# A change to a kernel

A Trainium2 kernel in Tile. Each change is traced through the code before it is run; then its result is given, and at the end why.

## The inputs

From the reference program:

~~~python
D_MODEL = 1024
BATCH = 1
SEQ = 1024
DEPTH = 2
GRID_W = 64
CTX_LEN = 256
BRANCH = 256
MIX_WIDTH = 4 * BRANCH
CONV_K = 3
ATT_HEADS = 4
ATT_KV_HEADS = 2
HEAD_DIM = 64
ROPE_THETA = 10000.0
Q_BLOCK = 128
HG_HEADS = 4
HG_DK = BRANCH // HG_HEADS
HG_DV = BRANCH // HG_HEADS
HG_CHUNK = 64
FN_GROUPS = 4
FN_DIM = BRANCH // FN_GROUPS
EPS = 1e-6
IN_SPLITS = (256, 256, 256, 256,
             256, 128, 128, 256,
             256, 256, 256, 256, 256,
             256, 256)
IN_COLS = 3584
DEPTH_2 = 1
N_ATTN_HEADS = 16
QK_NOPE_DIM = 64
QK_ROPE_DIM = 32
V_HEAD_DIM = 64
Q_LORA_RANK = 384
KV_LORA_RANK = 256
ATTN_SCALE = (QK_NOPE_DIM + QK_ROPE_DIM) ** -0.5
N_SSD_HEADS = 16
SSD_HEAD_DIM = 64
SSD_GROUPS = 2
HEADS_PER_GROUP = N_SSD_HEADS // SSD_GROUPS
SSD_STATE = 128
SSD_CONV = 5
SSD_CHUNK = 128
D_INNER = N_SSD_HEADS * SSD_HEAD_DIM
GN = SSD_GROUPS * SSD_STATE
XBC_WIDTH = D_INNER + 2 * GN
ATTN_WIDTH = N_ATTN_HEADS * V_HEAD_DIM
D_FF = 2816
FFN_CONV = 3
def setup_inputs(seed=0):
    out = dict(first_inputs(seed))
    for name, value in second_inputs(seed + 1).items():
        if name != "x":
            out[name + "_2"] = value
    return out
def setup_inputs(seed=0):
    import zlib
    import numpy as np
    out = dict(_drawn_inputs(seed))
    spreads = {}
    factors = {'ctx': 8.0,
     'c_ctx': 6.066,
     'q_norm_g': 8.0,
     'k_norm_g': 8.0,
     'hgrn_lb': 5.538,
     'hgrn_norm_g': 3.657,
     'ctx_2': 3.024,
     'q_norm_2': 8.0,
     'ssd_conv_b_2': 5.704,
     'ssd_d_2': 7.409,
     'ffn_conv_b_2': 8.0}
    for name, (base, spread) in spreads.items():
        noise = np.random.default_rng([zlib.crc32(name.encode()), seed]).standard_normal(out[name].shape)
        drawn = base * np.exp(spread * noise) if base else spread * noise
        out[name] = __import__('jax').numpy.asarray(drawn.astype(out[name].dtype))
    for name, factor in factors.items():
        out[name] = (out[name] * factor).astype(out[name].dtype)
    return out
~~~

## The kernel

This version passes the check below. Parts that the changes do not touch are left out, as marked.

~~~python
from contextlib import ExitStack
from itertools import chain, cycle
import numpy as np
import concourse.bacc as bacc
import concourse.bass as bass
import concourse.tile as tile
from concourse import mybir
from concourse.bass_utils import run_bass_kernel_spmd
F32 = mybir.dt.float32
F32R = mybir.dt.float32r
I32 = mybir.dt.int32
U32 = mybir.dt.uint32
# ... lines 13 to 17 left out
P = 128
T = 1024
TC = 256
TA = T + TC
D = 1024
EPS = 1e-6
LAT = ((0, 512), (512, 512))
CTX = ((T, TC),)
ALL = LAT + CTX
HG_LEVELS = (1, 2, 4, 8, 16, 32, 64)
WTILE = 512
# ... lines 29 to 33 left out
IN2_TILES = ("cq0 cq1 cq2 ckv0 ckv1 kd0 B0 B1 C0 C1 xs0 xs1 xs2 xs3 xs4 xs5 xs6 xs7 z0 z1 z2 z3 z4 z5 z6 z7").split()
VEC = {}
def _vec_layout():
    at = 0
    for name, n in (("norm_g", 16), ("b_mod", 48), ("conv_w", 12), ("q_norm_g", 2), ("k_norm_g", 2), ("hgrn_lb", 8),
                    ("hgrn_norm_g", 4), ("final_g", 8), ("act", 32), ("b_mod_2", 48), ("mix_pre", 8), ("mix_post", 8),
# ... lines 40 to 46 left out
def f32(t):
    return t.bitcast(F32)
EB, EH, EL, LOG, TAIL, MX, LAG = 3, 3, 3, (), 2, 4, 1
NP = 2
MM = 0.213
GD, GX, HW, FO_WAIT = 0.4, 2, 5, 1.5
# ... lines 53 to 58 stand in the diff
ENG_L = lambda k: (k.V,)
SW = 8.0, 0.4, 1.2, 1.5, 2.0
HG_WAIT = 14.0, 1.0, 3.0, 2.0, 2.0, 3.0
class Kern:
    def __init__(self, tc, ctx):
        self.tc = tc
        self.nc = nc = tc.nc
        self.V, self.G, self.S, self.PE = nc.vector, nc.gpsimd, nc.scalar, nc.tensor
        self.const = ctx.enter_context(tc.tile_pool(name="const", bufs=1))
        self.tp = ctx.enter_context(tc.tile_pool(name="tp", bufs=2))
        self.dram = ctx.enter_context(tc.tile_pool(name="dr", bufs=1, space=DRAM))
        self.ps = ctx.enter_context(tc.tile_pool(name="ps", bufs=2, space=PSUM))
        self.flip = 0
        self.pending = None
        self.filler = iter(())
        self.calls = 0
        self.lane, self.owed = iter(()), 0.0
    def vec(self, name, i=0, n=None):
        a, m = VEC[name]
        return self.vecs[:, a + i:a + i + (m if n is None else n)]
    def setup(self, io):
        V, G, S = self.V, self.G, self.S
# ... lines 81 to 90 left out
        S.activation(act.rearrange("p a k -> p (a k)"), self.vec("act"), AF.Silu)
        self.act = []
        for b in range(2):
            t = self.const.tile([P, 8, 4], F32R, name=f"act{b}")
            for s in range(2):
                a = act[:, 2 * b + s, :].rearrange("p (k o) -> p k o", o=1)
                S.activation(t[:, :, s:s + 1], a, AF.Copy)
                V.tensor_tensor(t[:, :, 2 + s:3 + s], a, f32(t)[:, :, s:s + 1], op=ALU.subtract)
            self.act.append(t)
        self.qg = self.const.tile([P, 2], F32, name="qg")
        V.tensor_scalar(self.qg, self.vec("q_norm_g"), 0.125, None, op0=ALU.mult)
        a = VEC["ssd_conv_w"][0]
        self.ssd_half = self.const.tile([P, 72], F32, name="ssd_half")
# ... lines 104 to 110 stand in the diff
        self.nc.sync.dma_start(out=out, in_=in_)
    def psum(self, tag="mm", shape=(P, 512), bufs=None):
        bufs = bufs or {"mm": 3, "t": 3, "o": 2}[tag]
        return self.ps.tile(list(shape), F32, tag=tag, name=tag, bufs=bufs)
    def tmp(self, tag, shape=(P, 512), dt=F32, bufs=2):
        bufs = {"sp": 3, "acc": 1}.get(tag, bufs)
        return self.tp.tile(list(shape), dt, tag=tag, name=tag, bufs=bufs)
    def ctmp(self, pool, tag, shape, bufs):
        return pool.tile(list(shape), F32, tag=tag, name=tag, bufs=bufs)
    def xtile(self, pool, n, name):
        if n == TC:
            return pool.tile([P, TC], F32R, tag="xc", name=name, bufs=16)
        return pool.tile([P, 512], F32R, tag="xb", name=name, bufs=32)
    def held(self, pool, tag, n):
        return pool.tile([P, n], F32, tag=f"{tag}_{n}", name=tag, bufs=1 if n == TC else 2)
    def evac(self, out, in_, scale=None):
        self.flip ^= 1
        if self.flip:
            self.S.activation(out, in_, AF.Copy, scale=1.0 if scale is None else scale)
        elif scale is None:
            self.V.tensor_copy(out, in_)
        else:
            self.V.tensor_scalar(out, in_, scale, None, op0=ALU.mult)
    def fill(self, n):
        self.calls += 1
        return next(self.filler, 0.0) if n and self.calls % n == 0 else 0.0
# ... lines 137 to 143 stand in the diff
            self.owed = 0.0
    def weights(self, ap, n, width=P, subs=None, raws=None):
        out = []
        for a in range(0, n, WTILE):
            m = min(WTILE, n - a)
            raw = (raws or self.wp).tile([P, WTILE], F32, tag="wr", name="wr", bufs=14 if raws else 3)[:, :m]
            hi = self.wp.tile([P, WTILE], F32R, tag="wh", name="wh", bufs=6)[:, :m]
            lo = self.wp.tile([P, WTILE], F32R, tag="wl", name="wl", bufs=6)[:, :m]
            self.load(raw, ap[:, a:a + m])
            self.S.activation(hi, raw, AF.Copy)
            (next(subs) if subs else self.G).tensor_tensor(lo, raw, f32(hi), op=ALU.subtract)
            out += [(hi[:, k:k + width], lo[:, k:k + width]) for k in range(0, m, width)]
# ... lines 156 to 162 left out
    def rsqrt(self, v, n, tag="rs"):
        V = self.V
        i = self.tmp(tag + "i", (P, 32), I32)
# ... lines 166 to 168 left out
        for it in range(3):
            t = self.tmp(tag + "t", (P, 32))
            V.tensor_tensor(t[:, :n], y, y, op=ALU.mult)
            V.scalar_tensor_tensor(t[:, :n], t[:, :n], -0.5, v, op0=ALU.mult, op1=ALU.mult)
            z = self.tmp(tag + "y", (P, 32))
# ... lines 174 to 176 left out
    def rstd(self, sq, n, count, heads=1):
        s = self.psum("t")
        self.rstd_sum(s, sq, n, heads)
        return self.rstd_spread(self.rstd_root(s, n // P * heads, count), n, heads)
    def rstd_sum(self, s, sq, n, heads):
        ones = self.bd2 if heads == 2 else self.one
        for j in range(n // P):
            self.PE.matmul(s[:, j * heads:(j + 1) * heads], sq[:, j * P:(j + 1) * P], ones)
    def rstd_root(self, s, n, count):
        v = self.tmp("rsv", (P, 32))
        self.V.tensor_scalar(v[:, :n], s[:, :n], 1.0 / count, EPS, op0=ALU.mult, op1=ALU.add)
        return self.rsqrt(v[:, :n], n)
    def rstd_spread(self, r, n, heads):
        nt = n // P
        b = self.psum("t")
        if heads > 1:
            w = self.tmp("nt")
            self.V.tensor_scalar(w[:, :n].rearrange("p (h d) -> p h d", d=P // heads),
                                 r.rearrange("p (h o) -> p h o", o=1).to_broadcast([P, heads * nt, P // heads]),
                                 1.0, 0.0, op0=ALU.mult, op1=ALU.add)
        for j in range(nt):
            rj = w[:, j * P:(j + 1) * P] if heads > 1 else r[:, j:j + 1].to_broadcast([P, P])
            self.PE.transpose(b[:, j * P:(j + 1) * P], rj, self.ident)
        return b[:, :n]
    def split(self, hi, lo, x):
        self.S.activation(hi, x, AF.Copy)
        self.V.tensor_tensor(lo, x, f32(hi), op=ALU.subtract)
    def modulation(self, w, act, bias, tiles, out, subs=None, raws=None):
        V, PE = self.V, self.PE
        subs = subs or cycle((V,))
        for j in tiles:
            row = self.psum()[0:4]
            for c in range(4):
                parts = self.weights(w[j // 4, c], 1024, 512, subs, raws)
                for k in range(2):
                    for i in range(2):
                        PE.matmul(row, act[:, 2 * c + k, :], parts[k][i], start=c + k + i == 0, stop=c + k + i == 5)
            r = self.tmp("sp")[0:4]
            self.S.activation(r, row, AF.Copy)
            t = self.psum()
            for i in range(4):
                PE.transpose(t[:, 4 * i:4 * i + 4], r[:, i * P:(i + 1) * P], self.ident[0:4, 0:4])
            tv = t[:, :16].rearrange("p (i a) -> p i a", a=4)
            u = self.tmp("mu", (P, 4, 2))
            V.tensor_tensor(u, tv[:, :, 0:2],
                            bias[:, j:j + 4].rearrange("p (i o) -> p i o", o=1).to_broadcast([P, 4, 2]), op=ALU.add)
            V.tensor_tensor(out[:, j:j + 4], u, tv[:, :, 2:4], op=ALU.add)
            yield 24 * MM
    def gain(self, scale, g, name):
        out = self.const.tile([P, 8, 2], F32, name=name)
# ... lines 227 to 239 stand in the diff
    def norm_apply(self, tiles, n, r, gain, shift, hi, lo):
        for k, x in enumerate(tiles):
            t = self.tmp("nt")[:, :n]
            self.V.scalar_tensor_tensor(t, x, gain[k], r, op0=ALU.mult, op1=ALU.mult)
            if k in NA:
                self.S.activation(t, t, AF.Identity, bias=shift[k])
                self.S.activation(hi[k], t, AF.Copy)
                self.G.tensor_tensor(lo[k], t, f32(hi[k]), op=ALU.subtract)
            else:
                self.S.activation(hi[k], t, AF.Identity, bias=shift[k])
                self.V.scalar_tensor_tensor(lo[k], t, shift[k], f32(hi[k]), op0=ALU.add, op1=ALU.subtract)
# ... lines 251 to 256 stand in the diff
                for k in range(k_tiles):
                    i = 0
                    for a, b in ((wk[k][0], xh[k]), (wk[k][0], xl[k]), (wk[k][1], xh[k])):
                        self.PE.matmul(ps, a, b, start=k + i == 0, stop=k == k_tiles - 1 and i == 2)
                        i += 1
                    if k < k_tiles - 1:
                        yield 3 * MM * n / 512
                use(t0, n, ps)
                yield 3 * MM * n / 512
        yield self.fill(fill)
    def run_all(self, lane):
        for _ in lane:
            pass
    def silu2(self, out, x, t):
        self.S.activation(t, x, AF.Tanh, scale=0.5)
        self.V.scalar_tensor_tensor(out, t, 1.0, x, op0=ALU.add, op1=ALU.mult)
    def spill(self, dst):
        def use(t0, n, ps):
            t = self.tmp("sp")
            self.evac(t[:, :n], ps)
            self.store(dst[:, t0:t0 + n], t[:, :n])
        return use
    def hybrid_in(self, x, layer, w_in, need_ctx, names, out):
        names = names.split()
        while names:
            now = names[:2] if names[0] == "fu0" else names[:1]
            names = names[len(now):]
            blocks = ALL if need_ctx or now[0][:2] in ("k0", "v0", "ff", "fb", "hi") else LAT
            ts = [self.dram.tile([P, TA], F32, name=f"{name}_{layer}") for name in now]
# ... lines 286 to 292 stand in the diff
            us = (pool.tile([P, T + 2], F32, tag="cu", name="cu"), pool.tile([P, TC + 2], F32, tag="cux", name="cux"))
            for u, n in zip(us, (T, TC)):
                G.memset(u[:, 0:1], 0.0)
                G.memset(u[:, n + 1:n + 2], 0.0)
            w = self.vec("conv_w", (layer * 2 + i) * 3, 3)
            def part(t0):
                return us[t0 >= T], t0 % T
            def c_in(t0, n, ps):
                u, s0 = part(t0)
                self.evac(u[:, 1 + s0:1 + s0 + n], ps)
            def v_in(t0, n, ps):
                u, s0 = part(t0)
                V.tensor_tensor(u[:, 1 + s0:1 + s0 + n], u[:, 1 + s0:1 + s0 + n], ps, op=ALU.mult)
            def b_in(t0, n, ps):
                u, s0 = part(t0)
                c = self.tmp("sp")[:, :n]
                V.tensor_scalar(c, u[:, s0:s0 + n], w[:, 0:1], None, op0=ALU.mult)
                for a in (1, 2):
                    V.scalar_tensor_tensor(c, u[:, s0 + a:s0 + a + n], w[:, a:a + 1], c, op0=ALU.mult, op1=ALU.add)
                V.tensor_tensor(c, c, ps, op=ALU.mult)
                self.store(y[i][:, t0:t0 + n], c)
            for kind, use in (("cc", c_in), ("cv", v_in), ("cb", b_in)):
                yield from self.project([w_in[IN_TILES.index(f"{kind}{i}")]], x, 8, blocks, [use])
    def gqa_heads(self, pool, src, n, gain):
        V, S = self.V, self.S
        x = self.ctmp(pool, "qx", (P, TA), 1)
        self.load(x[:, :n], src[:, :n])
        sums = self.psum("t")
        self.dense(3.0)
        for t0, m in ALL:
            if t0 < n:
                q = self.tmp("sq")
                S.activation(q[:, :m], x[:, t0:t0 + m], AF.Square)
                self.dense(0.7)
                self.rstd_sum(sums[:, t0 // P * 2:], q[:, :m], m, 2)
        r = self.rstd_root(sums, n // P * 2, 64)
        self.dense(3.0)
        for t0, m in ALL:
            if t0 >= n:
                continue
            self.dense(1.0)
            b = self.rstd_spread(r[:, t0 // P * 2:(t0 + m) // P * 2], m, 2)
            V.scalar_tensor_tensor(x[:, t0:t0 + m], x[:, t0:t0 + m], gain, b, op0=ALU.mult, op1=ALU.mult)
            if t0 < T:
                rope = self.ctmp(pool, "rope", (P, 2, 512), 1)
# ... lines 338 to 345 left out
        V = self.V
# ... lines 347 to 353 left out
        V.tensor_reduce(r, m, axis=AX.X, op=ALU.min)
# ... lines 355 to 358 left out
    def weigh(self, pool, out, keys, n, scores, v, beside, pieces):
        V, G, S, PE = self.V, self.G, self.S, self.PE
        o = self.psum("o")[:, :n]
        es, waiting, sent = [], [], []
# ... lines 363 to 368 left out
        for i, j in enumerate(keys):
# ... lines 370 to 373 left out
            lo = pool.tile([P, 512], F32R, tag="el", name="el", bufs=EL)[:, :n]
# ... lines 375 to 379 left out
            waiting.append((v(j), hi, lo))
# ... lines 381 to 388 left out
        for _ in beside or ():
# ... lines 390 to 399 left out
        V, S, PE = self.V, self.S, self.PE
# ... lines 401 to 416 left out
        V, G, S = self.V, self.G, self.S
# ... lines 418 to 428 left out
        V, S = self.V, self.S
# ... lines 430 to 445 left out
        V, S = self.V, self.S
# ... lines 447 to 500 left out
    def hgrn_bounds(self):
        V, S = self.V, self.S
        l = self.vec("hgrn_lb", 0, 8).rearrange("p (d l c) -> p d l c", d=2, l=2)
        out = []
        for s in (1, 0):
            d = self.const.tile([P, 2, 2], F32, name=f"lbd{s}")
            V.tensor_tensor(d, l[:, :, s], l[:, :, 1 - s], op=ALU.subtract)
            e = self.const.tile([P, 2, 2], F32, name=f"lbe{s}")
            S.activation(e, d, AF.Abs)
            S.activation(e, e, AF.Exp, scale=-1.0)
            S.activation(e, e, AF.Ln, bias=1.0)
            V.tensor_scalar(d, d, 0.0, None, op0=ALU.min)
            V.tensor_tensor(d, d, e, op=ALU.subtract)
            out.append(d)
        self.log_lb, self.log_1mlb = out
        self.lb_diff = self.const.tile([P, 2, 2], F32, name="lbdiff")
        V.tensor_tensor(self.lb_diff, self.log_1mlb, self.log_lb, op=ALU.subtract)
    def hgrn_gates(self, pool, src, layer, d, c):
        V, S = self.V, self.S
# ... lines 520 to 525 left out
        V.scalar_tensor_tensor(lf, x, 0.0, e, op0=ALU.min, op1=ALU.subtract)
        V.tensor_tensor(k, lf, x, op=ALU.subtract)
# ... lines 528 to 535 left out
        V.tensor_tensor(lf, lf, e, op=ALU.add)
        return lf, k
    def hgrn(self, pool, layer, src, need_ctx, y):
        V, G, S, PE = self.V, self.G, self.S, self.PE
# ... lines 540 to 552 left out
        for c in range(2):
# ... lines 554 to 603 left out
            for t0, n in ALL if need_ctx else LAT:
                ts = slice(t0, t0 + n)
                self.hgrn_block(pool, layer, c, t0, n, src, vt[:, ts], state, mask, [a[:, ts] for a in cums],
                                [k[:, ts] for k in keys], y)
    def hgrn_block(self, pool, layer, c, t0, n, src, vt, state, mask, cum, key, y):
        V, G, S, PE = self.V, self.G, self.S, self.PE
# ... lines 610 to 615 left out
        acc = [self.ctmp(pool, "sc", (P, 512), 3)[:, :n] for _ in range(2)]
# ... lines 617 to 676 left out
        sq = temp()
        S.activation(sq, os_, AF.Square, scale=0.5)
# ... lines 679 to 686 left out
    def fourier(self, pool, src, t0, n, chan, alt, pos, y):
        V, G, S, PE = self.V, self.G, self.S, self.PE
# ... lines 689 to 703 left out
        nt = nh // P
        ah = [pool.tile([P, 2, 256], F32R, tag=f"fah{j}", name="fah") for j in range(nt)]
        al = [pool.tile([P, 2, 256], F32R, tag=f"fal{j}", name="fal") for j in range(nt)]
        for j in range(nt):
            s = self.psum("t")
            self.dense(0.5)
# ... lines 710 to 720 left out
        for c in range(2):
            cs = slice(c * P, (c + 1) * P)
            pq = [self.psum("o")[:, :nh] for _ in range(2)]
            for j in range(nt):
                raw = pool.tile([P, T], F32, tag="fr", name="fr", bufs=2)[:, :n]
                hi = pool.tile([P, T], F32R, tag="fph", name="fph", bufs=2)[:, :n]
                lo = pool.tile([P, T], F32R, tag="fpl", name="fpl", bufs=2)[:, :n]
                self.load(raw, pos[j])
                S.activation(hi, raw, AF.Copy)
                (V if j % 2 else G).tensor_tensor(lo, raw, f32(hi), op=ALU.subtract)
                self.dense(FO_WAIT)
                for part in range(2):
                    ks = slice(part * nh, (part + 1) * nh)
                    for i, (l, r) in enumerate(((ah, hi), (ah, lo), (al, hi))):
                        PE.matmul(pq[part], l[j][:, part, cs], r[:, ks], start=j == 0 and i == 0,
                                  stop=part == 1 and j == nt - 1 and i == 2)
            for m in (mh, ml):
                PE.matmul(pq[0], m[:, cs], alt_row[:, :nh], start=False, stop=m is ml)
            a2 = self.psum("t")
            for j in range(nt):
                for x in (ah, al):
                    PE.matmul(a2[:, 0:2], x[j][:, 0, cs], alt_col, start=j == 0 and x is ah, stop=False)
            for m in (mh, ml):
                PE.matmul(a2[:, 0:2], m[:, cs], one_row, start=False, stop=m is ml)
            w = pool.tile([P, T], F32, tag="fy", name="fy", bufs=2)
            sn = pool.tile([P, T // 2], F32, tag="fs", name="fs", bufs=2)
            S.activation(sn[:, :nh], pq[1], AF.Copy)
            V.tensor_tensor(w[:, 0:nh], pq[0], sn[:, :nh], op=ALU.subtract)
# ... lines 749 to 769 stand in the diff
        for m in range(8):
            def use(t0_, n_, ps):
                old = self.ctmp(pool, "old", (P, 512), 2)[:, :n]
                self.load(old, h_old[s][m * P:(m + 1) * P, t0 - s * T:t0 - s * T + n])
                t = pool.tile([P, 512], F32, tag="h", name="h", bufs=10)[:, :n]
# ... lines 775 to 797 stand in the diff
                self.load(chan, io["fchan"])
                alt = (fp.tile([1, 512], F32R, name="alt_row"), fp.tile([P, 2], F32R, name="alt_col"),
                       fp.tile([1, 2], F32R, name="one_row"))
                a = self.ctmp(fp, "fs", (P, T // 2), 2)
                self.load(a[0:1], io["alt"][0:1])
                self.S.activation(alt[0], a[0:1], AF.Copy)
                self.S.activation(alt[2], a[0:1, 0:1].to_broadcast([1, 2]), AF.Copy)
                a = self.ctmp(fp, "fs", (P, T // 2), 2)
                self.load(a[:, 0:2], io["altc"])
                self.S.activation(alt[1], a[:, 0:2], AF.Copy)
                self.fourier(fp, src, 0, T, chan, alt, [io["fdft"][j] for j in range(4)], y)
                if need_ctx:
                    chan2 = fp.tile([P, 2 * P], F32, name="chan2")
                    self.G.tensor_scalar(chan2, chan, 2.0, 0.0, op0=ALU.mult, op1=ALU.add)
                    self.fourier(fp, src, T, TC, chan2, alt, [io["fdftc"]], y)
            self.dense_to(src, "k0 v0 q0 q1")
            with pool_of("gqa") as gp:
                self.gqa(gp, layer, src, need_ctx, y)
            with pool_of("hg") as hp:
                self.hgrn(hp, layer, src, need_ctx, y)
            self.run_all(self.lane)
        close_x()
        return y, src
    def first_block(self, io):
        tc, V = self.tc, self.V
        def pool_x(name):
            ctx = ExitStack()
            return ctx.enter_context(tc.tile_pool(name=name, bufs=1, side="right", reuse_waits="tile")), ctx
        mod = [self.const.tile([P, 24, 2], F32, name=f"mod{l}") for l in range(2)]
        mod2 = self.const.tile([P, 48, 2], F32, name="mod2")
# ... lines 828 to 897 stand in the diff
        for name in names.split():
            kind = name.rstrip("0123456789")
            i = int(name[len(kind):])
            w = w_in[IN2_TILES.index(name)]
            if name not in out:
                out[name] = self.dram.tile([P, TA], F32, name=f"s2_{name}")
            if kind not in ("xs", "B", "C"):
                yield from self.project([w], x, 8, blocks, [self.spill(out[name])], 1)
                done[name] = True
                continue
            n_all = sum(n for _, n in blocks)
            first = blocks[0][0]
            u = self.cpool.tile([P, T + 4], F32, tag="cu", name="cu")
            G.memset(u[:, 0:2], 0.0)
            G.memset(u[:, n_all + 2:n_all + 4], 0.0)
            yield from self.project([w], x, 8, blocks,
                                    [lambda t0, n, ps: self.evac(u[:, 2 + t0 - first:2 + t0 - first + n], ps)], 1)
            j = {"xs": 0, "B": 8, "C": 10}[kind] + i
            cw, b = self.ssd_half[:, 5 * j:5 * j + 5], self.ssd_half[:, 60 + j:61 + j]
            for t0, n in blocks:
                s0 = t0 - first
                c = self.tmp("sp")[:, :n]
                E = next(engines)
                E.tensor_scalar(c, u[:, s0:s0 + n], cw[:, 0:1], b, op0=ALU.mult, op1=ALU.add)
                for a in range(1, 5):
                    E.scalar_tensor_tensor(c, u[:, s0 + a:s0 + a + n], cw[:, a:a + 1], c, op0=ALU.mult, op1=ALU.add)
                t = self.tmp("sp")[:, :n]
                S.activation(t, c, AF.Tanh)
                V.scalar_tensor_tensor(t, t, 1.0, c, op0=ALU.add, op1=ALU.mult)
                self.store(out[name][:, t0:t0 + n], t)
            done[name] = True
    def normed_store(self, temp, src, blocks, gain, out):
        for t0, n in blocks:
            ts = []
            for x in src:
                t = temp()[:, :n]
                self.load(t, x[:, t0:t0 + n])
                ts.append(t)
            self.dense(4.0)
            s = self.psum("t")
            self.rstd_sum(s, self.sumsq(ts, n), n, 1)
            r = self.rstd_root(s, n // P, len(src) * P)
            self.dense(4.0)
            r = self.rstd_spread(r, n, 1)
# ... lines 942 to 944 left out
    def parts(self, pool, src, blocks):
        out = {}
        for t0, n in blocks:
            hs, ls = [], []
            for k, x in enumerate(src):
                t = self.ctmp(pool, "np", (P, 512), 4)[:, :n]
                self.load(t, x[:, t0:t0 + n])
                hs.append(pool.tile([P, n], F32R, name=f"np{t0}_{k}"))
                ls.append(pool.tile([P, n], F32R, name=f"nq{t0}_{k}"))
# ... lines 954 to 956 left out
    def mla_queries(self, pool, src, w_q, nope, rope):
        V, G, S = self.V, self.G, self.S
# ... lines 959 to 961 left out
        for m in (0, 8, 1, 2, 3, 4, 5, 6, 7, 9, 10, 11):
            wk = self.weights(w_q[m], 384)
            for t0, n in LAT:
# ... lines 965 to 978 left out
                lo = pool.tile([P, 512], F32R, tag="rl", name="rl", bufs=2)
# ... lines 980 to 983 left out
        V, G, S = self.V, self.G, self.S
        x = self.parts(pool, src["ckv"], ALL)
        def halves(tag, n, bufs=1):
            return [[pool.tile([P, n], F32R, name=f"{tag}{x}{h}") for x in "hl"] for h in range(2)]
# ... lines 988 to 994 left out
        for t0, n in ALL:
# ... lines 996 to 1015 left out
    def mla(self, mk, start, queries, close_q, before_last, io, y):
        V, G, S, PE = self.V, self.G, self.S, self.PE
# ... lines 1018 to 1022 left out
        if True:
# ... lines 1024 to 1078 left out
            first = maxima(0, 0, *LAT[0])
# ... lines 1080 to 1083 left out
            with self.tc.tile_pool(name="mla", bufs=1, side="left", reuse_waits="tile") as pool:
# ... lines 1085 to 1102 left out
        V, G, S, PE = self.V, self.G, self.S, self.PE
# ... lines 1104 to 1116 left out
        for t0, n in CTX + LAT:
# ... lines 1118 to 1160 left out
    def ssd(self, pool, src, done, steps, g, sums, y):
        V, G, S, PE = self.V, self.G, self.S, self.PE
# ... lines 1163 to 1174 left out
        for t0, n in CTX + LAT[::-1]:
# ... lines 1176 to 1200 left out
        def step(d, c, first):
# ... lines 1202 to 1220 left out
        for half, (t0, n) in enumerate(LAT):
# ... lines 1222 to 1227 left out
            for p in range(4 * g, 4 * g + 4):
# ... lines 1229 to 1255 left out
                acc = None
                for d in range(2):
# ... lines 1258 to 1271 left out
                    if acc is None:
                        acc = e
# ... lines 1274 to 1295 left out
    def ssd_all(self, pool, io, src, done, r_ssd, y):
        V, G, S = self.V, self.G, self.S
# ... lines 1298 to 1311 left out
        sums = [r_ssd[:, t0:t0 + n] for t0, n in LAT]
# ... lines 1313 to 1321 left out
        for (t0, n), s in zip(LAT, sums):
            V.tensor_copy(r_ssd[:, t0:t0 + n], self.rstd(s, n, D))
    def mixer_parts(self, pool, y, r_ssd, t0, n, ks):
        V, G, S = self.V, self.G, self.S
# ... lines 1326 to 1338 left out
    def mixer_out(self, y, early, close, r_ssd, w_out, blocks, beside):
        with ExitStack() as ctx:
            xp = ctx.enter_context(self.tc.tile_pool(name="mo_x", bufs=1, side="left", reuse_waits="tile"))
# ... lines 1342 to 1358 left out
    def add_square(self, acc, x, first):
        q = acc if first else self.tmp("sq")[:, :x.shape[1]]
        self.S.activation(q, x, AF.Square)
        if not first:
            self.V.tensor_tensor(acc, acc, q, op=ALU.add)
    def mixer_end(self, x_old, block, gain):
        t0, n, x_new, raw, acc = block
        V, G = self.V, self.G
# ... lines 1367 to 1393 left out
        V, S = self.V, self.S
        t0 = 510 * half
# ... lines 1396 to 1409 left out
        for b0, n, x, _, r in blocks:
# ... lines 1411 to 1413 left out
    def feed_forward(self, xp, xs, blocks, w_up, w_down, pre_gain, shift, post_gain, out, more):
        V, G, S, PE = self.V, self.G, self.S, self.PE
        with ExitStack() as ctx:
            hp = ctx.enter_context(self.tc.tile_pool(name="ff_h", bufs=1, side="left", reuse_waits="tile"))
            for half in range(2):
                hs = []
                for m in range(22):
# ... lines 1421 to 1428 left out
                    gs = xp.tile([P, 516], F32, tag="gs", name="gs", bufs=2)
# ... lines 1430 to 1433 left out
                    w, b = self.vec("ffn_conv_w", 3 * m, 3), self.vec("ffn_conv_b", m, 1)
                    c = self.ctmp(xp, "fc", (P, 514), 3)[:, :512]
# ... lines 1436 to 1441 left out
                    lo = hp.tile([P, 512], F32R, tag="fh", name="fhl", bufs=44)
                    self.split(hi, lo, c)
                    hs.append((hi, lo))
                    next(more, None)
                if half == 0:
                    xs = self.ffn_in(xp, 1, blocks, pre_gain, shift)
                else:
                    res = [f32(xp.tile([P, 514], F32R, tag="fx", name="res", bufs=16))[:, :512] for _ in range(8)]
                fs = []
                acc = self.tmp("acc")
                for m in range(8):
# ... lines 1453 to 1456 left out
                    self.add_square(acc, f, m == 0)
                    fs.append(f)
                r = self.rstd(acc, 512, D)
                for m, f in enumerate(fs):
                    o = res[m] if half else self.tmp(("nt", "sp")[m % 2])
                    for p0, p1, x, _ in self.of_blocks(blocks, 512 * half, 512 * half + 512):
                        self.load(o[:, p0 - 512 * half:p1 - 512 * half], x[m * P:(m + 1) * P])
                    V.scalar_tensor_tensor(f, f, post_gain[:, m:m + 1], r, op0=ALU.mult, op1=ALU.mult)
                    (V if m % 2 or m == 6 else G).tensor_tensor(o, o, f, op=ALU.add)
                    self.store(out[m * P:(m + 1) * P, 512 * half:512 * half + 512], o)
    def weight_pool(self, bufs):
# ... lines 1468 to 1481 stand in the diff
            mq = ExitStack()
            nope = [self.dram.tile([P, T], F32, name=f"qn{p}") for p in range(8)]
            rope = [[self.dram.tile([P, T], F32, name=f"qr{p}{a}") for a in "hl"] for p in range(4)]
            def lane():
                with tc.tile_pool(name="conv2", bufs=1, side="left", reuse_waits="tile") as self.cpool:
                    yield from self.second_in(x, w_in, "kd0 B0 C0 xs0 xs1 xs2 xs3 z0 z1 z2 z3 cq0 cq1 cq2 ckv0 ckv1 "
                                              "B1 C1 xs4 xs5 xs6 xs7 z4 z5 z6 z7", LAT, src, done, ENG_L(self))
                xctx.close()
                qpool = mq.enter_context(tc.tile_pool(name="mq", bufs=1, side="right", reuse_waits="tile"))
                yield from self.mla_queries(qpool, src["cq"], io["w_q_up"], nope, rope)
            self.lane = lane()
# ... lines 1493 to 1495 left out
        def before_last():
            rx = self.rows.enter_context(tc.tile_pool(name="rx", bufs=1, side="right", reuse_waits="tile"))
            for t0, n in ((0, 640), (640, 384)):
                blocks.append((t0, n, self.dram.tile([D, n], F32, name=f"x2_{t0}"),
                               self.dram.tile([D, n], F32, name=f"raw_{t0}"), rx.tile([P, n], F32, name=f"r_x{t0}")))
            self.early = mo.enter_context(tc.tile_pool(name="mo_p", bufs=1, side="right", reuse_waits="tile"))
            early.extend(self.mixer_parts(self.early, y, r_ssd, 0, 640, MO_ORDER[:3]))
        with tc.tile_pool(name="mk", bufs=1, side="left", reuse_waits="tile") as pool:
            start = self.mla_start(pool, src)
            self.mla(pool, start, (nope, rope), mq.close, before_last, io, y)
        def gated(chunk, g, name):
            t = self.const.tile([P, 8], F32, name=name)
            V.tensor_tensor(t, mod[:, 8 * chunk:8 * chunk + 8, 0], g, op=ALU.mult)
            return t
        g2, g5 = gated(2, self.vec("mix_post"), "g2"), gated(5, self.vec("ffn_post"), "g5")
        pre = self.gain(mod[:, 32:40], self.vec("ffn_pre"), "gainf")[:, :, 0]
        shift = [mod[:, 24 + k, 0:1] for k in range(8)]
        xs = []
        with ExitStack() as ctx:
            def first():
                yield from self.mixer_end(x1, blocks[0], g2)
                self.xp = ctx.enter_context(tc.tile_pool(name="ff_x", bufs=1, side="right", reuse_waits="tile"))
                xs.extend(self.ffn_in(self.xp, 0, blocks, pre, shift))
            self.mixer_out(y, early, mo.close, r_ssd, io["w_out_2"], blocks, (iter(()), first()))
            self.feed_forward(self.xp, xs, blocks, io["w_up"], io["w_down"], pre, shift, g5, out,
                              self.mixer_end(x1, blocks[1], g2))
    def run(self, io, out):
        self.io = io
# ... lines 1524 to 1582 left out
def _pack_second(a):
# ... lines 1584 to 1589 left out
    tiles = []
# ... lines 1591 to 1612 left out
    o["w_in"] = np.stack([_tiles(a["w_in"][l], order) for l in range(2)])
    o["w_mod"] = np.stack([_rows(a["w_mod"][l]) for l in range(2)])
    o["w_out"] = np.stack([_tiles(a["w_out"][l]) for l in range(2)])
# ... lines 1616 to 1646 left out
    io = {n: nc.dram_tensor(n, x.shape, mybir.dt.from_np(x.dtype), kind="ExternalInput").ap()
          for n, x in arrays.items()}
# ... lines 1649 to 1653 left out
~~~

## The check

Each version is built for the chip and then run in the instruction-level simulator with its race detector on. The run must end, and the outputs must be finite and agree with the reference within bounds. A version can fail by a data race, a semaphore race, a deadlock, NaN or inf, wrong values, a read of memory that it has not written, or a refusal by the build. The simulator fills memory that was never written with NaN and refuses most reads of bytes that still belong to an earlier tile. Tile gives a tile its slot at its first write; tiles of one tag take their slots in the order in which the code first writes them, while other ready work may be reordered; a deadlock over slots is found when the kernel is built.

## Change 1, to the kernel above

~~~diff
--- before.py
+++ after.py
@@ -53,6 +53,7 @@
 TINY = 1e-37
 MLA_ROT, MLA_TOP = (slice(64, 96), slice(32, 64)), (slice(96, 97), slice(0, 1))
 NA = 1, 4, 6
+HO = 1, 3, 5, 7
 MO = 5, 36
 MO_ORDER = [8, 0, 9, 1, 10, 2, 11, 3, 12, 4, 13, 5, 14, 6, 15, 7]
 ENG_C = lambda k: (k.V,)
@@ -104,7 +105,6 @@
         V.tensor_scalar(self.ssd_half, self.vecs[:, a:a + 72], 0.5, None, op0=ALU.mult)
         self.hgrn_half = self.const.tile([P, 4], F32, name="hgrn_half")
         V.tensor_scalar(self.hgrn_half, self.vec("hgrn_norm_g"), 0.5, None, op0=ALU.mult)
-        self.hgrn_bounds()
     def load(self, out, in_):
         self.nc.sync.dma_start(out=out, in_=in_)
     def store(self, out, in_):
@@ -137,7 +137,11 @@
     def dense(self, us):
         self.owed += us
         while self.owed > 0:
-            self.owed -= next(self.lane, us)
+            step = next(self.lane, us)
+            if step is None:
+                self.owed = 0.0
+            else:
+                self.owed -= step
     def dense_to(self, out, names):
         while not all(x in out for x in names.split()):
             next(self.lane)
@@ -227,13 +231,13 @@
         gb = g.rearrange("p (j o) -> p j o", o=1).to_broadcast([P, 8, 2])
         self.V.scalar_tensor_tensor(out, scale, 1.0, gb, op0=ALU.add, op1=ALU.mult)
         return out
-    def sumsq(self, tiles, n):
+    def sumsq(self, tiles, n, engine=None):
         acc = self.tmp("acc")[:, :n]
         for i, x in enumerate(tiles):
             q = acc if i == 0 else self.tmp("sq")[:, :n]
             self.S.activation(q, x, AF.Square)
             if i:
-                self.V.tensor_tensor(acc, acc, q, op=ALU.add)
+                (engine or self.V).tensor_tensor(acc, acc, q, op=ALU.add)
         return acc
     def norm_mod(self, tiles, n, gain, shift, hi, lo):
         self.norm_apply(tiles, n, self.rstd(self.sumsq(tiles, n), n, D), gain, shift, hi, lo)
@@ -251,6 +255,8 @@
     def project(self, ws, x, k_tiles, blocks, uses, fill=2):
         wks = [self.weights(w, k_tiles * P) for w in ws]
         for t0, n in blocks:
+            while (t0, n) not in x:
+                yield None
             xh, xl = x[t0, n]
             for wk, use in zip(wks, uses):
                 ps = self.psum()[:, :n]
@@ -286,7 +292,10 @@
             yield from self.project([w_in[IN_TILES.index(name)] for name in now], x, 8, blocks,
                                     [self.spill(t) for t in ts])
             out.update(zip(now, ts))
-    def hybrid_conv(self, pool, x, layer, w_in, need_ctx, y):
+    def hybrid_conv(self, pool_of, x, layer, w_in, need_ctx, y):
+        with pool_of("conv", "right") as pool:
+            yield from self.hybrid_conv_in(pool, x, layer, w_in, need_ctx, y)
+    def hybrid_conv_in(self, pool, x, layer, w_in, need_ctx, y):
         V, G, S = self.V, self.G, self.S
         blocks = ALL if need_ctx else LAT
         for i in range(2):
@@ -749,21 +758,21 @@
             V.tensor_tensor(w[:, nh + 1:n][:, ::-1], pq[0][:, 1:nh], sn[:, 1:nh], op=ALU.add)
             V.tensor_copy(w[:, nh:nh + 1], a2[:, 0:1])
             self.store(y[6 + c][:, t0:t0 + n], w[:, :n])
-    def hybrid_out(self, pool, layer, y, src, w_out, h_old, gate, t0, n):
+    def hybrid_out(self, pool, layer, y, src, w_out, h_old, gate, t0, n, beside):
         V, G, S = self.V, self.G, self.S
         s = int(t0 >= T)
         hs, ls = {}, {}
         for k in range(8):
             t = self.ctmp(pool, "yl", (P, 512), 2)[:, :n]
             self.load(t, y[k][:, t0:t0 + n])
-            z = self.ctmp(pool, "zl", (P, 512), 2)[:, :n]
+            z = self.tmp("nt")[:, :n]
             self.load(z, src[("cz", "az", "hz", "fz")[k // 2] + str(k % 2)][:, t0:t0 + n])
             S.activation(z, z, AF.Silu)
             V.tensor_tensor(t, t, z, op=ALU.mult)
             a = pool.tile([P, 512], F32R, tag="yb", name="yh", bufs=20)[:, :n]
             b = pool.tile([P, 512], F32R, tag="yb", name="yl", bufs=20)[:, :n]
             S.activation(a, t, AF.Copy)
-            G.tensor_tensor(b, t, f32(a), op=ALU.subtract)
+            (G if k in HO else V).tensor_tensor(b, t, f32(a), op=ALU.subtract)
             hs[k] = a
             ls[k] = b
         out = []
@@ -775,23 +784,35 @@
                 V.scalar_tensor_tensor(t, ps, gate[:, m, s:s + 1], old, op0=ALU.mult, op1=ALU.add)
                 out.append(t)
             self.run_all(self.project([w_out[m]], {(t0, n): (hs, ls)}, 8, ((t0, n),), [use], 0))
-        return out
-    def normed(self, xp, tiles, n, gain, shift):
-        hi = [self.xtile(xp, n, "xh")[:, :n] for _ in range(8)]
-        lo = [self.xtile(xp, n, "xl")[:, :n] for _ in range(8)]
-        self.norm_mod(tiles, n, gain, shift, hi, lo)
-        return hi, lo
-    def hybrid_mix(self, layer, io, x, need_ctx, close_x):
+            next(beside, None)
+            if m == 0:
+                sums = self.tmp("acc")[:, :n]
+            self.add_square(sums, out[m], m == 0)
+        self.run_all(beside)
+        return out, sums
+    def normed(self, xp, tiles, sums, t0, n, gain, shift, x):
+        s = self.psum("t")
+        self.rstd_sum(s, sums, n, 1)
+        r = self.rstd_root(s, n // P, D)
+        yield 3.0
+        r = self.rstd_spread(r, n, 1)
+        hi, lo = [[self.xtile(xp, n, f"x{a}")[:, :n] for _ in range(8)] for a in "hl"]
+        self.norm_apply(tiles, n, r, gain, shift, hi, lo)
+        x[t0, n] = hi, lo
+        yield 10.0
+    def hybrid_mix(self, layer, io, x, need_ctx, inputs, close_x):
         def pool_of(name, side="left"):
             return self.tc.tile_pool(name=f"{name}{layer}", bufs=1, side=side, reuse_waits="tile")
         w = io["w_in"][layer]
         y = [self.dram.tile([P, TA], F32, name=f"y{layer}_{k}") for k in range(8)]
         src = {}
-        with pool_of("conv", "right") as pool:
+        if True:
             self.lane = chain(
                 self.hybrid_in(x, layer, w, need_ctx, "fu0 fu1 k0 v0 q0 q1 ff0 fb0 hi0 hq0 ff1 fb1 hi1 hq1", src),
-                self.hybrid_conv(pool, x, layer, w, need_ctx, y),
+                self.hybrid_conv(pool_of, x, layer, w, need_ctx, y),
                 self.hybrid_in(x, layer, w, need_ctx, "cz0 cz1 az0 az1 hz0 hz1 fz0 fz1", src))
+            for us in inputs:
+                self.dense(us)
             self.dense_to(src, "fu0 fu1")
             with pool_of("fo") as fp:
                 chan = fp.tile([P, 2 * P], F32, name="chan")
@@ -828,70 +849,92 @@
         h = (io["xT"], io["ctxT"])
         xp, xctx = pool_x("xp0")
         x = {}
-        with tc.tile_pool(name="start", bufs=6, side="left", reuse_waits="tile") as sp:
-            first = self.modulation(io["w_mod"][0], self.act[0], self.vec("b_mod", 0, 24), (8, 12, 0, 4), mod[0],
-                                    cycle((V, self.G, V)), sp)
-            tiles, sums = {}, {}
-            for t0, n in ALL:
+        def inputs():
+            with tc.tile_pool(name="start", bufs=6, side="left", reuse_waits="tile") as sp:
+                first = self.modulation(io["w_mod"][0], self.act[0], self.vec("b_mod", 0, 24), (8, 12, 0, 4), mod[0],
+                                        cycle((V, self.G)), sp)
+                def load(t0, n):
+                    s = int(t0 >= T)
+                    out = []
+                    for k in range(8):
+                        out.append(sp.tile([P, n], F32, name=f"h{t0}_{k}", bufs=1))
+                        self.load(out[-1], h[s][k * P:(k + 1) * P, t0 - s * T:t0 - s * T + n])
+                    return out
                 next(first)
-                s = int(t0 >= T)
-                tiles[t0] = []
-                for k in range(8):
-                    t = sp.tile([P, n], F32, name=f"h{t0}_{k}", bufs=1)
-                    self.load(t, h[s][k * P:(k + 1) * P, t0 - s * T:t0 - s * T + n])
-                    tiles[t0].append(t)
-                sums[t0] = sp.tile([P, n], F32, name=f"sums{t0}", bufs=1)
-                for k, t in enumerate(tiles[t0]):
-                    self.add_square(sums[t0], t, k == 0)
-            self.run_all(first)
-            gain = self.gain(mod[0][:, 8:16], self.vec("norm_g", 0, 8), "gain0")
-            for t0, n in ALL:
-                s = int(t0 >= T)
-                x[t0, n] = hi, lo = [[self.xtile(xp, n, f"x{a}")[:, :n] for _ in range(8)] for a in "hl"]
-                self.norm_apply(tiles[t0], n, self.rstd(sums[t0], n, D), [gain[:, k, s:s + 1] for k in range(8)],
-                                [mod[0][:, k, s:s + 1] for k in range(8)], hi, lo)
+                tiles = load(*LAT[0])
+                sums = self.sumsq(tiles, 512)
+                next(first)
+                r = self.rstd(sums, 512, D)
+                self.run_all(first)
+                gain = self.gain(mod[0][:, 8:16], self.vec("norm_g", 0, 8), "gain0")
+                for t0, n in ALL:
+                    s = int(t0 >= T)
+                    if t0:
+                        tiles = load(t0, n)
+                        sums = self.sumsq(tiles, n)
+                        yield 5.0
+                    yield from self.normed(xp, tiles, sums, t0, n, [gain[:, k, s:s + 1] for k in range(8)],
+                                           [mod[0][:, k, s:s + 1] for k in range(8)], x)
         self.filler = chain(
             self.modulation(io["w_mod"][0], self.act[0], self.vec("b_mod", 0, 24), (16, 20), mod[0]),
             self.modulation(io["w_mod"][1], self.act[0], self.vec("b_mod", 24, 24), range(0, 24, 4), mod[1]),
             self.modulation(io["w_mod_2"], self.act[1], self.vec("b_mod_2"), range(0, 48, 4), mod2))
-        y, src = self.hybrid_mix(0, io, x, True, xctx.close)
+        y, src = self.hybrid_mix(0, io, x, True, inputs(), xctx.close)
         xp, xctx = pool_x("xp1")
         x = {}
         h1 = (self.dram.tile([D, T], F32, name="h1"),)
-        gain = self.gain(mod[1][:, 8:16], self.vec("norm_g", 8, 8), "gain1")
-        with tc.tile_pool(name="out0", bufs=1, side="left", reuse_waits="tile") as pool:
-            for t0, n in ALL:
-                s = int(t0 >= T)
-                ts = self.hybrid_out(pool, 0, y, src, io["w_out"][0], h, mod[0][:, 16:24], t0, n)
-                if s == 0:
-                    for m, t in enumerate(ts):
-                        self.store(h1[0][m * P:(m + 1) * P, t0:t0 + n], t)
-                x[t0, n] = self.normed(xp, ts, n, [gain[:, k, s:s + 1] for k in range(8)],
-                                       [mod[1][:, k, s:s + 1] for k in range(8)])
-        y, src = self.hybrid_mix(1, io, x, False, xctx.close)
+        gain1 = self.gain(mod[1][:, 8:16], self.vec("norm_g", 8, 8), "gain1")
+        def inputs1(y, src, xp, x):
+            with tc.tile_pool(name="out0", bufs=1, side="left", reuse_waits="tile") as pool:
+                more = iter(())
+                for t0, n in ALL:
+                    s = int(t0 >= T)
+                    ts, sums = self.hybrid_out(pool, 0, y, src, io["w_out"][0], h, mod[0][:, 16:24], t0, n, more)
+                    if s == 0:
+                        for m, t in enumerate(ts):
+                            self.store(h1[0][m * P:(m + 1) * P, t0:t0 + n], t)
+                    more = self.normed(xp, ts, sums, t0, n, [gain1[:, k, s:s + 1] for k in range(8)],
+                                       [mod[1][:, k, s:s + 1] for k in range(8)], x)
+                yield 5.0
+                yield from more
+        self.hgrn_bounds()
+        y, src = self.hybrid_mix(1, io, x, False, inputs1(y, src, xp, x), xctx.close)
         self.rp = self.rows.enter_context(tc.tile_pool(name="rows", bufs=1, side="right", reuse_waits="tile"))
         xp, xctx = pool_x("xp2")
         cp, cctx = pool_x("xp2c")
         x = {}
         gain = self.gain(mod2[:, 8:16], self.vec("mix_pre"), "gain2")
         x1 = self.dram.tile([D, T], F32, name="x1")
-        with tc.tile_pool(name="out1", bufs=1, side="left", reuse_waits="tile") as pool:
-            ts = []
-            for k in range(8):
-                t = pool.tile([P, 512], F32, tag="h", name="h", bufs=10)[:, :TC]
-                self.load(t, io["ctx2T"][k * P:(k + 1) * P])
-                ts.append(t)
-            x[T, TC] = self.normed(cp, ts, TC, [gain[:, k, 1:2] for k in range(8)],
-                                   [mod2[:, k, 1:2] for k in range(8)])
-            for t0, n in LAT:
-                ts = self.hybrid_out(pool, 1, y, src, io["w_out"][1], h1, mod[1][:, 16:24], t0, n)
-                r = self.rstd(self.sumsq(ts, n), n, D)
-                for k, t in enumerate(ts):
-                    V.scalar_tensor_tensor(t, t, self.vec("final_g", k, 1), r, op0=ALU.mult, op1=ALU.mult)
-                    self.store(x1[k * P:(k + 1) * P, t0:t0 + n], t)
-                x[t0, n] = self.normed(xp, ts, n, [gain[:, k, 0:1] for k in range(8)],
-                                       [mod2[:, k, 0:1] for k in range(8)])
-        return x, x1, mod2, xctx, cctx
+        def normed2(pool, ts, sums, t0, n):
+            s = self.psum("t")
+            self.rstd_sum(s, sums, n, 1)
+            r = self.rstd_root(s, n // P, D)
+            yield 3.0
+            r = self.rstd_spread(r, n, 1)
+            sums = self.tmp("sp")[:, :n]
+            for k, t in enumerate(ts):
+                V.scalar_tensor_tensor(t, t, self.vec("final_g", k, 1), r, op0=ALU.mult, op1=ALU.mult)
+                self.store(x1[k * P:(k + 1) * P, t0:t0 + n], t)
+                self.add_square(sums, t, k == 0)
+            yield 10.0
+            yield from self.normed(xp, ts, sums, t0, n, [gain[:, k, 0:1] for k in range(8)],
+                                   [mod2[:, k, 0:1] for k in range(8)], x)
+        def inputs2(y, src):
+            with tc.tile_pool(name="out1", bufs=1, side="left", reuse_waits="tile") as pool:
+                ts = []
+                for k in range(8):
+                    t = pool.tile([P, 512], F32, tag="h", name="h", bufs=10)[:, :TC]
+                    self.load(t, io["ctx2T"][k * P:(k + 1) * P])
+                    ts.append(t)
+                self.run_all(self.normed(cp, ts, self.sumsq(ts, TC), T, TC, [gain[:, k, 1:2] for k in range(8)],
+                                         [mod2[:, k, 1:2] for k in range(8)], x))
+                more = iter(())
+                for t0, n in LAT:
+                    ts, sums = self.hybrid_out(pool, 1, y, src, io["w_out"][1], h1, mod[1][:, 16:24], t0, n, more)
+                    more = normed2(pool, ts, sums, t0, n)
+                yield 5.0
+                yield from more
+        return x, x1, mod2, inputs2(y, src), xctx, cctx
     def second_in(self, x, w_in, names, blocks, out, done, engines):
         V, G, S = self.V, self.G, self.S
         engines = cycle(engines)
@@ -1468,14 +1511,18 @@
         ctx = ExitStack()
         self.wp = ctx.enter_context(self.tc.tile_pool(name="wp", bufs=bufs, side="left", reuse_waits="tile"))
         return ctx
-    def second_block(self, io, x, x1, mod, xctx, cctx, out):
+    def second_block(self, io, x, x1, mod, inputs, xctx, cctx, out):
         tc, V, G, S = self.tc, self.V, self.G, self.S
         src = {}
         w_in = io["w_in_2"]
         y = [self.dram.tile([P, T], F32, name=f"y2_{k}") for k in range(16)]
         r_ssd = self.rp.tile([P, T], F32, name="r_ssd")
-        with tc.tile_pool(name="conv2c", bufs=1, side="left", reuse_waits="tile") as self.cpool:
-            self.run_all(self.second_in(x, w_in, "kd0 B0 B1 xs0 xs1 xs2 xs3 xs4 xs5 xs6 xs7 ckv0 ckv1", CTX, src, {}, ENG_C(self)))
+        with tc.tile_pool(name="conv2c", bufs=1, side="right", reuse_waits="tile") as self.cpool:
+            self.lane = self.second_in(x, w_in, "kd0 B0 B1 xs0 xs1 xs2 xs3 xs4 xs5 xs6 xs7 ckv0 ckv1", CTX, src, {},
+                                       ENG_C(self))
+            for us in inputs:
+                self.dense(us)
+            self.run_all(self.lane)
         cctx.close()
         with tc.tile_pool(name="ssd", bufs=1, side="left", reuse_waits="tile") as pool:
             done = {}
~~~

### Trace

1. The diff in order.
- `HO = 1, 3, 5, 7`: a constant that selects engines.
- `hgrn_bounds()` leaves `setup` and runs between the two `hybrid_mix` calls.
- `dense` accepts `None`. `sumsq` gains an unused `engine` argument.
- `project` yields `None` while its block is missing from `x`.
- `hybrid_conv` opens its own "conv" pool on the right.
- `hybrid_out`: `z` moves from "zl" to "nt" (2 slots), the `lo` subtract alternates G/V, square sums go into "acc" (1 slot), and a `beside` generator is stepped once per m.
- `normed` becomes a generator that uses PSUM "t". `hybrid_mix` drives `inputs` against the lane.
- `first_block` turns into the generators `inputs`, `inputs1` and `inputs2`.
- `second_block` receives `inputs`, and "conv2c" moves to the right side.

2. `hgrn_bounds`: does layer 0 read `log_lb` before it exists? The body of `hgrn_gates` is partly left out. The tiles are `[P, 2, 2]`, indexed by direction and c with no layer axis. They hold the log-sigmoid of `l[:,1]-l[:,0]` and its complement, so there is one bound for one layer. In layer 0 the printed `lf` and `k` are already a log-sigmoid and its complement. This is consistent with use in layer 1 alone, but the deciding lines are hidden.

3. `dense` and `project`: can a wait for `x` spin forever? On `None`, `dense` sets `owed = 0.0` and returns to the producer. `dense_to` and `run_all` ignore `None`, so they need a complete `x`. Both come after `for us in inputs`. Layer 0's `inputs` fills all three of `ALL`. `inputs1` fills (0,512) and (512,512) through `beside`, and (1024,256) through `yield from more`. In `second_block` the lane reads only `CTX`, which `run_all(self.normed(cp, ...))` fills before the first yield. Every loop ends.

4. Closures. `inputs` uses the enclosing `x` and `xp`, which are rebound after `hybrid_mix(0)`; that call exhausts the generator first. `inputs1(y, src, xp, x)` takes its values as arguments. `inputs2` uses `x`, `xp`, `cp` and `gain` in their last binding, and gets layer 1's `y` and `src` as arguments. The return order `x, x1, mod2, inputs, xctx, cctx` matches `second_block`'s parameters; the call in `run` is not printed.

5. Layer 0 start. `first` has four items: two `next` calls, then `run_all`, all before `gain`. `mod[0][:, 0:16]` is therefore written before it is read. `r = self.rstd(sums, 512, D)` is never used; it costs two "t" tiles, which are written and released. `sums` is still the same "acc" tile when `normed` reads it. For t0=512 the new "acc" comes after block 0's `rstd_sum` in the code. Nothing printed in the lane uses "acc", "t" or "rs*", so no lane tile waits for `r` across `yield 3.0`.

6. Lane state held across yields: "fu0 fu1" holds 4 of 6 "wh" and at most one unfinished "mm" bank. Of "wh", "mm" and "t" the input generator needs only "t" during that time. `hybrid_out`, which needs "wh" and "mm", finishes for all blocks before the first yield of `inputs1` or `inputs2`. No open accumulation is disturbed.

7. The filler. Each layer makes 13 + 6 + 8 = 27 calls with fill 2; `hybrid_out` adds 24 calls in layer 0, which keeps parity. Layer 0 gives 13 fills. The queue is 2 + 6 + 12 items, so `mod[0]` gate and `mod[1]` are complete before `gain1` and `inputs1`. Layer 1's 13 or more fills cover the remaining 7 of `mod2` before `gain2`.

8. "acc" in `hybrid_out`: one slot, two blocks overlapping. At m=0, `next(beside, None)` comes first; it emits `rstd_sum` on the old sums, then `sums = self.tmp("acc")`. The old tile's last reader precedes the new tile and depends on nothing in the new block.

9. "h", 10 slots, with `normed`. Block 1 takes h9 at m=0 and h10 at m=1. `norm_apply` of block 0 is emitted at m=1, before h11. This order needs no reordering.

10. "h" with `normed2`: in latent block 1, m=2 wants a slot of block 0, whose last reader `norm_apply` is emitted only at m=3. Is there a slot cycle? Counting the ctx tiles, block 0 has sequence numbers 9..16 and block 1 has 17..24; 19 needs 9. The write of 19 waits for `norm_apply`, which needs the "sp" sums, "t", "nt" and `xtile` slots. The "sp" sums were finished at m=1, with "sq" tiles emitted before the blocked Square of `out[2]`. "nt" is preceded only by block 1's `z` tiles, and these need "yb" slots freed by block 0's matmuls alone. `xb` has 32 slots for 2×16 tiles. "mm" has 3 banks, so m=3's matmuls are not stuck behind m=2's. Ready work may be reordered, so `norm_apply` can run ahead of the blocked write. No tag closes a loop.

11. `sums = self.tmp("sp")` across `yield 10.0`: in the last `normed2` the lane writes many "sp" tiles (3 slots) meanwhile. A later lane tile may wait for `sums` to be released, that is, for `rstd_sum` after the yield. That matmul needs only `sums` and a "t" bank. `sums` itself follows the lane's earlier "sp" tiles, which hold no yield inside and depend on `x[T, TC]`, already written. The wait is one-way, so this too is delay rather than deadlock. Overwriting is excluded, because slot reuse waits for the reader.

12. "yb" 20 slots over ctx block 2 of layer 0: its tiles wait for block 1's eight projects. Those wait for h slots from block 0's `norm_apply`, whose "nt" tiles precede block 2's `z` in order. Acyclic.

13. Pools. On the right: xp, then conv, with conv leaving when `hybrid_conv_in` ends, before `close_x`. In block two: rows, xp2, xp2c, conv2c; conv2c exits before `cctx.close()`. On the left, "start", "out0" and "out1" exit when their generators are exhausted, before "fo" or "ssd" opens. Space: "start" loses the three `sums` tiles and "out" loses "zl"; conv2c's roughly 4 KiB beside "out1" is offset by zl's 4 KiB.

14. Operands: `G`/`V` subtracts read SBUF only, and G gets no PSUM. `add_square` writes fp32 SBUF; `rstd_sum` on `[:, :256]` makes two matmuls, which match `n // P`. The PSUM page of the Trainium skill gives one matmul at most one bank, and "mm", "t" and "o" remain 3+3+2 = 8 banks. `x1` and `h1` are tracked DRAM tiles, so deferring their stores moves their ordering with them.

15. Weighing: no certain fault appears. The riskiest new access is the "sp" `sums` tile held across the lane in `normed2`, together with the late release of "h". Both are closed by `self.rstd_sum(s, sums, n, 1)` and `norm_apply` needing nothing from the waiting tiles. The residue is the hidden part of `hgrn_gates`, hidden callers, and how the builder schedules step 10. The forecast is a pass.

Verdict before the run: it passes the check (chance of passing: 83 in 100).

### Result

The version passed the check.

## Why change 1 passed

A near version deadlocked:

~~~text
DeadlockException: Deadlock detected!
Tile cu_17407 (needed by I-17408, InstMemset from kernel.py::954) is waiting for a slot of tag 'cu' (without tag= or offset=, a tile's tag is its name) of pool 'conv2c' (bufs=1); all of that tag's slots are held by cu_17330.
Tile acc_16904 (needed by I-16907, InstActivation from kernel.py::1404) is waiting for a slot of tag 'acc' (without tag= or offset=, a tile's tag is its name) of pool 'tp' (bufs=1); all of that tag's slots are held by acc_16707.
[cut]
~~~

From that version to this one:

~~~diff
--- before.py
+++ after.py
@@ -759,5 +759,5 @@
             V.tensor_copy(w[:, nh:nh + 1], a2[:, 0:1])
             self.store(y[6 + c][:, t0:t0 + n], w[:, :n])
-    def hybrid_out(self, pool, layer, y, src, w_out, h_old, gate, t0, n, sums, beside):
+    def hybrid_out(self, pool, layer, y, src, w_out, h_old, gate, t0, n, beside):
         V, G, S = self.V, self.G, self.S
         s = int(t0 >= T)
@@ -783,10 +783,12 @@
                 t = pool.tile([P, 512], F32, tag="h", name="h", bufs=10)[:, :n]
                 V.scalar_tensor_tensor(t, ps, gate[:, m, s:s + 1], old, op0=ALU.mult, op1=ALU.add)
-                self.add_square(sums, t, m == 0)
                 out.append(t)
             self.run_all(self.project([w_out[m]], {(t0, n): (hs, ls)}, 8, ((t0, n),), [use], 0))
             next(beside, None)
+            if m == 0:
+                sums = self.tmp("acc")[:, :n]
+            self.add_square(sums, out[m], m == 0)
         self.run_all(beside)
-        return out
+        return out, sums
     def normed(self, xp, tiles, sums, t0, n, gain, shift, x):
         s = self.psum("t")
@@ -888,6 +890,5 @@
                 for t0, n in ALL:
                     s = int(t0 >= T)
-                    sums = self.tmp("acc")[:, :n]
-                    ts = self.hybrid_out(pool, 0, y, src, io["w_out"][0], h, mod[0][:, 16:24], t0, n, sums, more)
+                    ts, sums = self.hybrid_out(pool, 0, y, src, io["w_out"][0], h, mod[0][:, 16:24], t0, n, more)
                     if s == 0:
                         for m, t in enumerate(ts):
@@ -911,5 +912,5 @@
             yield 3.0
             r = self.rstd_spread(r, n, 1)
-            sums = self.tmp("acc")[:, :n]
+            sums = self.tmp("sp")[:, :n]
             for k, t in enumerate(ts):
                 V.scalar_tensor_tensor(t, t, self.vec("final_g", k, 1), r, op0=ALU.mult, op1=ALU.mult)
@@ -930,6 +931,5 @@
                 more = iter(())
                 for t0, n in LAT:
-                    sums = self.tmp("acc")[:, :n]
-                    ts = self.hybrid_out(pool, 1, y, src, io["w_out"][1], h1, mod[1][:, 16:24], t0, n, sums, more)
+                    ts, sums = self.hybrid_out(pool, 1, y, src, io["w_out"][1], h1, mod[1][:, 16:24], t0, n, more)
                     more = normed2(pool, ts, sums, t0, n)
                 yield 5.0
~~~

The easiest place to break is `normed2` of latent block 0, stepped by `next(beside, None)` inside block 1's `hybrid_out`. Its line `sums = self.tmp("sp")[:, :n]` keeps the build free of a cycle.

In the near version that line asked for "acc", which has one slot. Block 1's own "acc" was first written at m=0, so the slot was already taken when `normed2`, at m=1, wanted another. Block 1's tile is freed only after all eight squares. From m=2 those need "h" slots (10), held by block 0 until `norm_apply`, and `norm_apply` needs the sums that wait for "acc".

The message fits: `acc_16904` is needed by I-16907, an Activation, and `normed2` emits multiply, store, Square right after the tile. `acc_16707` is then likely block 1's tile, declared before `hybrid_out`. The `cu` entry is likely a consequence.

With "sp" the new sums need no slot of block 1, so `norm_apply` can run ahead and free "h". Taking "acc" after `next(beside, None)` also puts the old tile's reader first in code; whether that alone matters is not run.

The deciding rule, that same-tag tiles are first written in code order and wait for a free slot, comes from the check's text and the message.

On a chip. No chip run of this version is shown, and a pass in the simulator leaves that open.

The trace in hindsight. The forecast was right. Step 10 decided it: it followed "h" tile 19 needing tile 9, `norm_apply` emitted at m=3, and the sums lying in "sp". It did not say that one "acc" slot would have closed the loop; the near run shows that. Step 8 gives the right order for two "acc" tiles.

Step 12, "its tiles wait for block 1's eight projects", holds for 12 of block 2's 16 "yb" tiles. With 20 slots, the first four wait only for block 0's projects. The conclusion stands.

Steps 2 and 4 rested on left-out lines (`hgrn_gates`, the call in `run`); the pass settles both for this check. Step 10's reliance on reordering, and step 11's "sp" tile held across `yield 10.0`, are settled for this build.

To carry over. When a generator from one block is stepped inside the next block's loop, list each tile it takes from a one-slot tag, and check whether the present holder's release depends, through another tag's slots, on that generator finishing.
